# A change to a kernel

A Trainium2 kernel in raw Bass. Each change is traced through the code before it is run; then its result is given, and at the end why.

## The inputs

From the reference program:

~~~python
D_MODEL = 2048
BATCH = 1
SEQ = 256
DEPTH = 2
NORM_EPS = 1e-6
BLOCK = 128
LRU_WIDTH = 1024
LRU_BLOCKS = 8
LRU_BLOCK_DIM = LRU_WIDTH // LRU_BLOCKS
CONV_WIDTH = 4
LRU_C = 8.0
SWA_Q_HEADS = 16
SWA_KV_HEADS = 2
SWA_HEAD_DIM = 64
SWA_GROUP = SWA_Q_HEADS // SWA_KV_HEADS
SWA_WIDTH = SWA_Q_HEADS * SWA_HEAD_DIM
SWA_KV_WIDTH = SWA_KV_HEADS * SWA_HEAD_DIM
WINDOW = 128
EVEN_SPLITS = [LRU_WIDTH, LRU_WIDTH, SWA_WIDTH, SWA_KV_WIDTH, SWA_KV_WIDTH, SWA_WIDTH]
EVEN_IN = sum(EVEN_SPLITS)
EVEN_MIX = LRU_WIDTH + SWA_WIDTH
MLA_HEADS = 8
MLA_Q_RANK = 768
MLA_KV_RANK = 512
MLA_NOPE = 128
MLA_ROPE = 64
MLA_V = 128
MLA_WIDTH = MLA_HEADS * MLA_V
ROPE_THETA = 10000.0
DIFF_HEADS = 8
DIFF_QK = 64
DIFF_V = 2 * DIFF_QK
DIFF_QK_WIDTH = DIFF_HEADS * 2 * DIFF_QK
DIFF_WIDTH = DIFF_HEADS * DIFF_V
DIFF_LAYER_IDX = 1
DIFF_LAMBDA_INIT = 0.8 - 0.6 * math.exp(-0.3 * DIFF_LAYER_IDX)
ODD_IN = sum(ODD_SPLITS)
ODD_MIX = MLA_WIDTH + DIFF_WIDTH
GRID_W = 64
CTX_LEN = 256
def setup_inputs(seed=0):
    out = dict(first_inputs(seed))
    for name, value in second_inputs(seed + 1).items():
        if name != "x":
            out[name + "_2"] = value
    return out
def setup_inputs(seed=0):
    import zlib
    import numpy as np
    out = dict(_drawn_inputs(seed))
    spreads = {}
    factors = {'l0_gate_x_b': 8.0,
     'l0_gate_a_b': 8.0,
     'l0_sinks': 6.919,
     'l1_q_norm': 8.0,
     'l1_kv_norm': 8.0,
     'l1_lambda_q2': 4.414,
     'l1_lambda_k2': 3.03,
     'l1_subln': 4.736,
     'norm_w_2': 4.799,
     'final_norm_w_2': 2.816}
    for name, (base, spread) in spreads.items():
        noise = np.random.default_rng([zlib.crc32(name.encode()), seed]).standard_normal(out[name].shape)
        drawn = base * np.exp(spread * noise) if base else spread * noise
        out[name] = __import__('jax').numpy.asarray(drawn.astype(out[name].dtype))
    for name, factor in factors.items():
        out[name] = (out[name] * factor).astype(out[name].dtype)
    return out
~~~

## The kernel

This version passes the check below. Parts that the changes do not touch are left out, as marked.

~~~python
from contextlib import ExitStack
import numpy as np
import concourse.bass as bass
from concourse import mybir
F32 = mybir.dt.float32
F32R = mybir.dt.float32r
ALU = mybir.AluOpType
ACT = mybir.ActivationFunctionType
AX = mybir.AxisListType.X
ds = bass.ds
P = 128
T = 256
TT = T // P
D = 2048
KT = D // P
EPS = 1e-6
N_PARAM, N_MISC = (7, 7), 7
RING = 4
SLOT = 1152
LRU_W = 1024
SWA_Q, SWA_KV, SWA_D = 1024, 128, 64
C_K = 2 * LRU_W + SWA_Q
C_V = C_K + SWA_KV
C_G = C_V + SWA_KV
Q_RANK, KV_RANK, ROPE_D = 768, 512, 64
CQ_T, CKV_T = Q_RANK // P, KV_RANK // P
C_MG = Q_RANK + KV_RANK + ROPE_D
C_DIFF = C_MG + 1024
MLA_SCALE = float(192) ** -0.5
LAMBDA_INIT = 0.8 - 0.6 * float(np.exp(-0.3))
RET_H = 8
K_SCALE = float(128) ** -0.5
NEG = -1.0e30
STAGES = [("lru", 4, 8), ("kv", 1, 8), ("swa", 4, 8), ("out0", 4, 8),
          ("cq", 3, 8), ("diff", 4, 16), ("mla", 4, 8), ("out1", 4, 8),
          ("ret", 8, 16), ("four", 8, 8), ("out2", 4, 16), ("conv", 16, 16), ("out3", 4, 16)]
DMAS = {"lru": 2, "kv": 5, "swa": 2, "out0": 1, "cq": 1, "diff": 1, "mla": 1, "out1": 1,
        "ret": 2, "four": 2, "out2": 1, "conv": 1, "out3": 1}
COUNT = {s: n for s, n, _ in STAGES}
PIECES = {s: p for s, _, p in STAGES}
BANKS = {"diff": (0, 1, 2, 3), "mla": (2, 4, 0, 1, 3), "ret": (0, 2, 1, 3, 4), "conv": (0, 1, 2, 3)}
BANKS = {s: BANKS.get(s, (0, 1)) for s, _, _ in STAGES}
PAIRS = {"lru": ((0, 1), (2, 3)), "swa": ((2, 3), (0, 1)), "cq": ((0, 1), (2, 3)), "four": ((2, 3), (0, 1)),
         "out0": ((2, 3), (0, 1)), "out1": ((2, 3), (0, 1)), "out2": ((2, 3), (0, 1)), "out3": ((0, 1), (2, 3))}
FULLS = {s: 0 if s == "mla" else len(b) - 1 for s, b in BANKS.items()}
PIECE0, BANK0, FULL0, LAND0 = {}, {}, {}, {}
_g = _b = _f = _l = 0
for _s, _n, _p in STAGES:
    PIECE0[_s], BANK0[_s], FULL0[_s], LAND0[_s] = _g, _b, _f, _l
    _g, _b, _f = _g + _n * _p, _b + _n * len(BANKS[_s]), _f + _n * FULLS[_s]
    _l += _n * _p // RING * 16 * DMAS[_s]
ADA_RING, ADA_N, ADA_K = 4, 512, D // P
_units = [("swa", i, (0, 1, 5, 6)) for i in range(4)] + [("out0", i, range(8)) for i in (1, 2, 3)]
_units += [("cq", i, range(8)) for i in (1, 2)] + [("diff", i, (0, 1, 2, 3, 4, 9, 10, 11, 12, 13)) for i in range(4)]
_units += [("mla", i, (4, 5, 5, 6, 6, 7)) for i in (1, 2, 3)]
_units += [("out1", 0, (1, 3, 3, 4, 4, 5)), ("out1", 1, range(8))]
ADA_AT, ADA_SUM = {}, {}
_where = [(s, i, p) for s, i, ps in _units for p in ps]
for _n, _at in enumerate(_where):
    ADA_AT[_at] = ADA_AT.get(_at, ()) + (_n,)
_first = [(s, i) for s in ("swa", "out0", "cq", "diff", "mla", "out1") for i in range(COUNT[s])]
for _n in range(8):
# ... lines 63 to 69 stand in the diff
LOOPS["conv"] = [(0, 1), (1, 2), (2, 5), (5, 6), (6, 9), (9, 16)]
G_L0, G_L1, G_MOD, CONV_W, CONV_B, GX_B, GA_B, LAM = (
    (0, 0), (0, 16), (0, 32), (0, 64), (0, 96), (0, 104), (0, 112), (0, 120))
ADA_B, G_Q, G_KV, G_SUB, C_X = (1, 0), (1, 96), (1, 102), (1, 106), (1, 107)
CONV3_W, C_CTX = (2, 0), (2, 96)
def constants():
    f = np.float32
    ident = np.eye(P, dtype=f)
    i = np.arange(P)[:, None]
    j = np.arange(P)[None, :]
    causal = np.where(j <= i, 0.0, NEG).astype(f)
    before = np.where(j > i, 0.0, NEG).astype(f)
    zero = np.zeros((P, P), f)
    band = np.concatenate([causal, before, causal], 1)
    full = np.concatenate([causal, zero, causal], 1)
    pos = np.arange(T, dtype=f)
    def rotation(half):
        m = np.zeros((P, P), f)
        for d in range(half):
            m[half + d, d] = -1.0
            m[d, half + d] = 1.0
        return m
    def tables(ang):
        c, s = np.cos(ang).astype(f), np.sin(ang).astype(f)
        return np.concatenate([c, c], 0), np.concatenate([s, s], 0)
    freq = (f(10000.0) ** (-np.arange(32, dtype=f) / f(32))).astype(f)
    cos64, sin64 = tables((pos[None, :] * freq[:, None]).astype(f))
    rot = rotation(32)
    rot[64:, 64:] = rot[:64, :64]
    first = np.concatenate([ident, band, full, np.concatenate([cos64, cos64], 0),
                            np.concatenate([sin64, sin64], 0), rot], 1)
    inv = (f(10000.0) ** (-np.arange(32, dtype=f) / f(32))).astype(f)
    row = (np.arange(T) // 64).astype(f)
    col = (np.arange(T) % 64).astype(f)
    cos128, sin128 = tables(np.concatenate([row[None] * inv[:, None], col[None] * inv[:, None]], 0).astype(f))
    k = np.arange(T)
    ang = 2 * np.pi * ((k[:, None] * k[None, :]) % T) / T
    dc, dsn = (np.cos(ang) / 16).astype(f), (np.sin(ang) / 16).astype(f)
    cs = np.concatenate([dc, dsn], 1).reshape(2, P, 2 * T).transpose(1, 0, 2).reshape(P, -1)
    even, odd = dc[P:].copy(), -dsn[P:]
    even[0] *= 0.5
    odd[0] = dc[0]
    ns = np.concatenate([even, odd], 1)
    rel = (k[None, :] - k[:, None]).astype(f).reshape(2, P, T).transpose(1, 0, 2).reshape(P, -1)
    up = np.broadcast_to(pos + 1, (P, T))
    down = np.broadcast_to(T - pos, (P, T))
    left = np.concatenate([(T - 1 - k).reshape(2, P).T, k.reshape(2, P).T], 1).astype(f)
    second = np.concatenate([cs, ns, np.maximum(rel, 0), np.maximum(-rel, 0), cos128, sin128,
                             rotation(64), up, down, left], 1)
    return np.ascontiguousarray(first, dtype=f), np.ascontiguousarray(second, dtype=f)
def build(nc, d, out, stop_after=None):
    ctx = ExitStack()
    with ctx:
        phase = [ctx]
        def sb(name, shape, dt=F32):
            return phase[0].enter_context(nc.sbuf_tensor(name, shape, dt))
        sems = {}
        def sem(name):
            sems[name] = ctx.enter_context(nc.semaphore(name))
            return sems[name]
# ... lines 130 to 132 left out
        x = sb("x_res", [P, TT, D])
# ... lines 134 to 155 left out
        ada_ring = sb("ada_ring", [P, ADA_RING, ADA_N])
        acc_x = sb("acc_x", [P, 2, ADA_N])
        acc_c = sb("acc_c", [P, 2, ADA_N])
# ... lines 159 to 170 left out
        acc_x2 = sb("acc_x2", [P, ADA_N])
# ... lines 172 to 194 left out
        ada_ring2 = y[:, 16 * T:24 * T].rearrange("p (r n) -> p r n", r=ADA_RING)
        ada_ring3 = const_b[:, 1536:3584].rearrange("p (r n) -> p r n", r=ADA_RING)
# ... lines 197 to 220 left out
        s_au = sem("ada_piece_used")
        s_aps = sem("ada_cols_in_psum")
        s_acol = sem("ada_cols_read")
# ... lines 224 to 226 left out
        s_ctx = sem("ctx_landed")
        s_gain = sem("gain_landed")
        s_inv = sem("last_root_ready")
        s_first = sem("first_tokens_scaled")
        s_second = sem("last_tokens_scaled")
        s_out = sem("out_stored")
        s_set = sem("cleared")
        s_pps = sem("params_in_psum")
        s_pc = sem("params_ready")
        s_pe_ = sem("setup_exp")
        s_dec = sem("decay_logs")
        s_stw = sem("state_weights")
        s_n = {k: sem(f"norm_{k}") for k in ("sum", "mean", "root", "diag", "rows", "rows_sb", "psum", "tile", "hi", "lo")}
        s_added = sem("residual_added")
        s_fin = sem("tokens_scaled")
        s_yh = sem("mix_hi")
        s_yl = sem("mix_lo")
        s_gbias = sem("gate_bias_landed")
        S = {}
        for stage, names in {
            "lru": ("conv", "gates", "gate", "tanh", "sig", "y"),
            "swa": ("gate", "scores", "max", "exp", "prob", "probT", "probT_sb", "o", "y"),
            "cq": ("squares", "sums", "mean", "root", "gained", "hi", "lo"),
            "diff": ("gate", "scores", "max", "exp", "prob", "probT", "probT_sb", "o", "sq", "sum", "mean", "root", "y"),
            "mla": ("gate", "rot", "rope", "scores", "max", "exp", "prob", "probT", "probT_sb", "o", "y"),
            "ret": ("gate", "arg", "tables", "rot", "rope", "state", "state_sb", "scaled", "scores", "decayed",
                    "o", "sq", "mean", "root", "tok", "tokT", "y"),
            "four": ("gate", "folded", "cols", "cols_sb", "rows", "rows_sb", "o", "y"),
            "conv": ("prod", "turned", "y"),
        }.items():
            S[stage] = {k: sem(f"{stage}_{k}") for k in names}
        block = ctx.enter_context(nc.Block())
        order = [s for s, _, _ in STAGES]
        last = order if stop_after is None else order[:order.index(stop_after) + 1]
        def wanted(stage):
            return stage in last
        def stage_loop(eng, stage, unit, post, before):
            for first, end in LOOPS.get(stage, [(0, 1), (1, COUNT[stage])]):
                if end == first:
                    continue
                if end == first + 1:
                    unit(first, (lambda p: post(p, first - 1)) if first else before, first)
                else:
                    with eng.Fori(first, end) as i:
                        unit(i, lambda p: post(p, i - 1), first)
        def nothing(p):
            pass
        def squeezed(post, i):
            def hook(p):
                post(2 * p, i)
                post(2 * p + 1, i)
            return hook
        def placed(steps):
            def hook(p):
                for step in steps.get(p, ()):
                    step()
            return hook
        NORM_BANKS = {0: 0, 1: 8, 3: 16, 4: 24, 5: 32}
        def ada_steps(stage, first, i, p):
            if (stage, first, p) in ADA_AT:
# ... lines 287 to 299 stand in the diff
                at = (7, 10, 13) if stage == "diff" else (6, 3, 6) if stage == "cq" else (7, 5, 7)
                return n, 4 * n, at[0], acc_x[:, n % 2, :], acc_c[:, n % 2, :], at[1], at[2], None
# ... lines 302 to 309 stand in the diff
        FOURS = [(4 * q, 4) for q in range(4)]
        GROUPS = {"out0": FOURS, "out1": [FOURS[0], FOURS[2], FOURS[3], FOURS[1]]}
        GROUPS["out2"] = GROUPS["out3"] = [(2 * q, 2) for q in range(8)] + [(KT + f, n) for f, n in FOURS]
        MIX0 = {"out0": 0, "out1": 4, "out2": 8, "out3": 20}
        def out_cols(i):
            return i * -512 + (D - 512)
        NORM_OF = {"lru": 0, "cq": 1, "ret": 4, "conv": 5}
        def out_pair(stage, p):
            return (0, 1, 4, 5, 6, 7, 2, 3)[p] if stage == "out1" else p
        @block.sync
        def _(sp):
            for t in range(TT):
                sp.dma_start(x[:, t, :], d["x"][0, t * P:(t + 1) * P, :]).then_inc(s_x[t], 16)
            def two_blocks(t, src):
                return lambda r: r[:, 512 * t:512 * t + 512].rearrange("p (s n) -> p s n", s=2), src
            def sources(stage, i, p):
                if stage == "lru":
                    w = d["l0_w_in"][:, 0:2 * LRU_W].rearrange("(t p) (s n) -> p t s n", p=P, s=2)
                    return [two_blocks(t, w[:, 2 * p + t, :, ds(256 * i, 256)]) for t in range(2)]
                if stage == "kv":
                    w = d["l0_w_in"].rearrange("(t p) n -> p t n", p=P)
                    kk = w[:, 2 * p:2 * p + 2, C_K:C_K + SWA_KV].rearrange("p t (g n) -> p t g n", g=2)
                    def dup(t, n):
                        return lambda r: r[:, t * 384:t * 384 + 256].rearrange("p (g u n) -> p g u n", g=2, u=2)\
                            [:, :, n, :]
                    return [(dup(t, n), kk[:, t, :, :]) for t in range(2) for n in range(2)] + [
                        (lambda r: r[:, 0:768].rearrange("p (t c) -> p t c", t=2)[:, :, 256:384],
                         w[:, 2 * p:2 * p + 2, C_V:C_V + SWA_KV])]
                if stage == "swa":
                    w = d["l0_w_in"].rearrange("(t p) n -> p t n", p=P)
                    def part(n):
                        return lambda r: r[:, 0:1024].rearrange("p (t s n) -> p t s n", t=2, s=2)[:, :, n, :]
                    return [(part(0), w[:, 2 * p:2 * p + 2, ds(256 * i + 2 * LRU_W, 256)]),
                            (part(1), w[:, 2 * p:2 * p + 2, ds(256 * i + C_G, 256)])]
                if stage in ("out0", "out1", "out2", "out3"):
                    name = {"out0": "l0_w_out", "out1": "l1_w_out", "out2": "ev_w_out_2", "out3": "od_w_out_2"}[stage]
                    w = d[name]
                    if len(w.shape) == 3:
                        w = w.rearrange("o k n -> (o k) n")
                    w = w.rearrange("(t p) n -> p t n", p=P)
                    return [(lambda r: r[:, 0:1024].rearrange("p (t n) -> p t n", t=2),
                             w[:, 2 * out_pair(stage, p):2 * out_pair(stage, p) + 2, ds(out_cols(i), 512)])]
                if stage == "cq":
                    w = d["l1_w_in"].rearrange("(t p) n -> p t n", p=P)
                    n = 320 if isinstance(i, int) and i == 2 else 512
                    return [(lambda r: r[:, 0:2 * n].rearrange("p (t n) -> p t n", t=2),
                             w[:, 2 * p:2 * p + 2, ds(512 * i, n)])]
                if stage == "diff":
                    w = d["l1_w_in"][:, C_DIFF:C_DIFF + 4096].rearrange("(t p) (s n) -> p t s n", p=P, s=4)
                    return [(lambda r: r[:, 0:1024].rearrange("p (s n) -> p s n", s=4), w[:, p, :, ds(256 * i, 256)])]
                if stage == "mla":
                    if p < 4:
                        w = d["l1_w_in"].rearrange("(t p) n -> p t n", p=P)
                        return [(lambda r: r[:, 0:1024].rearrange("p (t n) -> p t n", t=4),
                                 w[:, 4 * p:4 * p + 4, ds(256 * i + C_MG, 256)])]
                    if p < 6:
                        w = d["l1_w_ukv"].rearrange("(t p) n -> p t n", p=P)
                        return [(lambda r: r[:, 0:1024].rearrange("p (t n) -> p t n", t=2),
                                 w[:, 2 * (p - 4):2 * (p - 4) + 2, ds(512 * i, 512)])]
                    w = d["l1_w_uq"].rearrange("(t p) n -> p t n", p=P)
                    return [(lambda r: r[:, 0:1152].rearrange("p (t n) -> p t n", t=3),
                             w[:, 3 * (p - 6):3 * (p - 6) + 3, ds(384 * i, 384)])]
                if stage == "ret":
                    w = d["ev_w_in_2"].rearrange("o (t p) n -> p (o t) n", p=P)
                    qk = w[:, :, 0:2048].rearrange("p t (s n) -> p t s n", s=2)
                    vg = w[:, :, 2048:6144].rearrange("p t (s n) -> p t s n", s=2)
                    return [(lambda r: r[:, 0:256].rearrange("p (s n) -> p s n", s=2), qk[:, p, :, ds(128 * i, 128)]),
                            (lambda r: r[:, 256:768].rearrange("p (s n) -> p s n", s=2), vg[:, p, :, ds(256 * i, 256)])]
                if stage == "four":
                    w = d["ev_w_in_2"].rearrange("o (t p) n -> p (o t) n", p=P)[:, :, 6144:10240]\
                        .rearrange("p t (s n) -> p t s n", s=2)
                    return [two_blocks(t, w[:, 2 * p + t, :, ds(256 * i, 256)]) for t in range(2)]
                w = d["od_w_in_2"].rearrange("o (t p) (s n) -> p (o t) s n", p=P, s=4)
                return [(lambda r: r[:, 0:1024].rearrange("p (s n) -> p s n", s=4), w[:, p, :, ds(256 * i, 256)])]
            def load_ada(stage, i, a, k):
# ... lines 385 to 392 stand in the diff
            def unit(stage):
                def load(i, hook, first=0):
                    for p in range(PIECES[stage]):
                        g = PIECE0[stage] + PIECES[stage] * i + p
                        pieces = sources(stage, i, p)
                        if not isinstance(g, int) or g >= RING:
                            sp.wait_ge(s_lo, g - (RING - 1))
                        for dst, src in pieces:
                            sp.dma_start(dst(w_raw[:, p % RING, :]), src).then_inc(s_w[p % RING], 16)
                        for a, k in ada_steps(stage, first, i, p):
                            if stage == "ret" and first == 0 and k == 0:
                                sp.wait_ge(s_n["psum"], NORM_BANKS[3] + 8)
                            if stage == "four" and first == 1 and k == 0:
                                sp.wait_ge(S["ret"]["o"], COUNT["ret"])
                            load_ada(stage, i, a, k)
                return load
            for stage in last:
                stage_loop(sp, stage, unit(stage), lambda p, i: None, nothing)
            if stop_after is None:
                for h in range(2):
                    for t in range(TT):
                        sp.wait_ge((s_first, s_second)[t], h + 1)
                        sp.dma_start(out[0, t * P:(t + 1) * P, h * D // 2:(h + 1) * D // 2],
                                     x[:, t, h * D // 2:(h + 1) * D // 2]).then_inc(s_out, 16)
                sp.wait_ge(s_out, 16 * 2 * TT)
        def view(ap, *dims):
            names = " ".join("abc"[:len(dims)])
            return ap.rearrange(f"p ({names}) -> p {names}", **dict(zip("abc", dims)))
        def norm_scratch(k):
            scratch, n = (scr_a, 4) if k < 2 else (scr_b, 8)
            return (view(scratch[:, 0:512 * n], n, 512), view(scratch[:, 512 * n:512 * n + 256], TT, P),
                    scratch[:, 512 * n + 256:512 * n + 512])
        lru_x = view(scr_a[:, 0:518], 2, 259)
        lru_xc, lru_g, lru_gi, lru_gr, lru_r, lru_u, lru_sg = (
            scr_a[:, 518 + 512 * n:1030 + 512 * n] for n in range(7))
        gate_w = scr_a[:, 4102:4614].rearrange("p (b w n) -> p b w n", b=2, w=2)
        swa_q, swa_g = scr_a[:, 0:512], scr_a[:, 512:1024]
        swa_k, swa_v = scr_a[:, 1024:1280], view(scr_a[:, 1280:1408], TT, 64)
        swa_s, swa_t = scr_a[:, 1408:2944], scr_a[:, 2944:4480]
        at_q, at_k, at_v, at_g = (scr_a[:, 512 * n:512 * n + 512] for n in range(4))
        dif_s, dif_t = scr_a[:, 2048:3584], scr_a[:, 3584:4352]
        dif_o, dif_sq, dif_r = scr_a[:, 2048:2560], scr_a[:, 2560:3072], scr_a[:, 3072:3584]
        cq_r = view(scr_a[:, 3584:4096], 2, T)
        cq_sq = view(y[:, 0:(CQ_T + CKV_T) * T], CQ_T + CKV_T, T)
        mla_s, mla_t = scr_a[:, 2048:2816], scr_a[:, 2816:3584]
        mla_qr0, mla_qr = scr_a[:, 3584:3840], scr_a[:, 4096:4352]
        ret_qk, ret_tmp, _, _, ret_kc, ret_vc, ret_S, ret_D, ret_xi = (
            scr_b[:, 512 * n:512 * n + 512] for n in range(9))
        ret_vg = view(scr_b[:, 1024:2048], TT, 2 * T)
        ret_sq, ret_tok = ret_kc, ret_vc
        four_u, four_g = scr_b[:, 0:512], scr_b[:, 512:1024]
        four_c, four_f = view(scr_b[:, 1024:1536], 2, T), view(scr_b[:, 2048:2560], 2, T)
        four_e, four_o = view(scr_b[:, 1536:1792], 2, P), view(scr_b[:, 1792:2048], 2, P)
        conv_gc, conv_prod = view(scr_b[:, 0:1024], TT, 512), view(scr_b[:, 1024:2048], TT, 512)
        conv_y = scr_b[:, 2048:2560]
        gate_rows = scr_b[:, 2560:4608]
        out_t = view(scr_b[:, 0:1024], TT, 512)
        def pcol(which, n, width=1):
            tile, first = which
            return pc[:, tile, ds(first + n, width)]
        def landed(eng, stage, i, p):
            per = 16 * DMAS[stage]
            eng.wait_ge(s_w[p % RING], LAND0[stage] + per * (i * (PIECES[stage] // RING) + p // RING + 1))
        def width(stage, i):
            return {"kv": 768, "ret": 768, "mla": None}.get(stage, 1024)
# ... lines 458 to 492 left out
        def mix_dst(stage, kt):
            if stage == "out0" and kt < 8:
                return cn, kt
            second = stage in ("out2", "out3") and not (isinstance(kt, int) and kt >= KT)
            return (act2, kt) if second else (act, kt % KT)
        @block.gpsimd
        def _(pool):
# ... lines 500 to 516 left out
            if wanted("ret"):
# ... lines 518 to 520 left out
                pool.wait_ge(s_acol, ADA_RET)
                pool.dma_start(const_b[:, :], d["const_b"]).then_inc(s_cb, 16)
            if wanted("four"):
# ... lines 524 to 527 left out
                pool.dma_start(gate_rows, d["ada_b_2"][0, 2 * D:3 * D].partition_broadcast(P)).then_inc(s_gbias, 16)
# ... lines 529 to 532 left out
            if wanted("conv"):
                pool.wait_ge(s_n["lo"], NORM_BANKS[5] + 8)
                pool.dma_start(gate_rows, d["ada_b_2"][1, 2 * D:3 * D].partition_broadcast(P)).then_inc(s_gbias, 16)
# ... lines 536 to 539 left out
        def _(sc):
# ... lines 541 to 554 left out
            def norm_sums(k, src, ready):
                for t in range(TT):
                    ready(t)
                    nc.scalar.drain()
                    last = nc.scalar.activation(scr_a[:, 0:D] if k == 0 else junk, src[:, t, :], ACT.Square,
# ... lines 560 to 581 left out
            def out_sums(stage):
                def added(i):
# ... lines 584 to 586 left out
                    else:
                        sc.wait_ge(s_added, (0 if stage == "out2" else COUNT["out2"]) + i + 1)
# ... lines 589 to 912 left out
                        mix("out1", p - 6)
                stage_loop(sc, "mla", split("mla"), mla_and_mix, squeezed(diff, COUNT["diff"] - 1))
            if wanted("out1"):
                n = COUNT["mla"] - 1
                post1, sums1 = out_sums("out1")
                stage_loop(sc, "out1", split("out1"), post1, placed({
                    0: mixes("out1", 2),
                    2: [step(mla, 2, n), step(mla, 4, n)],
                    5: [step(mla, 6, n)],
                    6: [y_ready("mla"), *mixes("out1", 3)]}))
            if wanted("ret"):
                stage_loop(sc, "ret", split("ret"), ret, placed({
                    **norm_steps([second_block], 4, act, shift(ada_x, 0)), 0: [context_root], 10: [decay_to_end], 14: [lambda: sc.wait_ge(s_stw, 2)]}))
            if wanted("four"):
                def four_and_mix(p, i):
                    four(p, i)
                    if p == 5:
                        sc.wait_ge(S["ret"]["y"], COUNT["ret"] + 1)
                        mix_pair(i)
                stage_loop(sc, "four", split("four"), four_and_mix, squeezed(ret, COUNT["ret"] - 1))
            if wanted("out2"):
                n = COUNT["four"] - 1
                post2, sums2 = out_sums("out2")
                stage_loop(sc, "out2", split("out2"), post2, placed({
                    1: [lambda: mix_pair(KT // 2 - 1), step(four, 2, n)],
                    3: [step(four, 4, n), projections_through("out2"), *mixes("out2", 8, 9)],
                    4: mixes("out2", 10),
                    5: [step(four, 6, n)],
                    7: [y_ready("four"), *mixes("out2", 11)]}))
            if wanted("conv"):
                def conv_and_mix(p, i):
                    conv(p, i)
                    if p == 10:
                        mix_pair(i - 8)
                split("conv")(0, placed(after_out(5, sums2, shift(ada_x, 48))))
                with sc.Fori(1, 9) as i:
                    split("conv")(i, lambda p: conv(p, i - 1))
                with sc.Fori(9, COUNT["conv"]) as i:
                    split("conv")(i, lambda p: conv_and_mix(p, i - 1))
            if wanted("out3"):
                n = COUNT["conv"] - 1
                post3, sums3 = out_sums("out3")
                stage_loop(sc, "out3", split("out3"), post3, placed({
                    1: [lambda: mix_pair(KT // 2 - 1)],
                    2: [step(conv, 2, n), projections_through("out3"), *mixes("out3", 8, 9)],
                    4: mixes("out3", 10),
                    8: [y_ready("conv"), *mixes("out3", 11)]}))
                sums3()
                norm_root(6)
                sc.wait_ge(s_inv, 1)
                for h in range(2):
                    half = slice(h * D // 2, (h + 1) * D // 2)
                    copy(x[:, 0, half], gained[:, 0, half], scale=stat[:, 3, 0:1]).then_inc(s_first, 1)
        @block.vector
        def _(ve):
            drain = nc.vector.drain
            tt = nc.vector.tensor_tensor
            stt = nc.vector.scalar_tensor_tensor
            ts = nc.vector.tensor_scalar
            def ada_column(stage, group):
# ... lines 973 to 979 stand in the diff
                r = tt(ada_x[:, ds(first, 4)], PS[:, bank, 500:504], pcol(ADA_B, first, 4), ALU.add)
                if c is not None:
# ... lines 982 to 988 stand in the diff
                    sums = ((1, acc_c[:, n, :]), (0, acc_x[:, n, :]))
                ve.wait_ge(s_aw[k % ADA_RING], (a - k) * 4 + 16 * (k // ADA_RING + 1))
                w = ada_ring_of(stage)[:, k % ADA_RING, :]
                for c, acc in sums:
                    cond = silu_c[:, c, k:k + 1]
                    if k == 0:
                        last = ts(acc, w, cond, None, ALU.mult)
                    else:
                        last = stt(acc, w, cond, acc, ALU.mult, ALU.add)
                last.then_inc(s_au, 1)
                drain()
            def split(stage):
                def run(i, hook, first=0):
                    for p in range(PIECES[stage]):
                        g = pieces_before(stage, i) + p
                        ve.wait_ge(s_hi, g + 1)
                        for dst, src in layouts(stage, i, p):
                            last = tt(dst(w_lo[:, p % RING, :]), src(w_raw[:, p % RING, :]),
                                      dst(w_hi[:, p % RING, :]).bitcast(F32), ALU.subtract)
                        last.then_inc(s_lo, 1)
                        hook(p)
                        group = ada_group(stage, first, i)
                        if group and p == group[6]:
                            ada_column(stage, group)
                        for a, k in ada_steps(stage, first, i, p):
                            ada_step(stage, a, k)
                return run
            def root(k):
                ve.wait_ge(s_n["sum"], SUMS[k] + 1)
                if k in (1, 2, 5, 6):
                    nc.vector.tensor_reduce(stat[:, 0, :], parts[:, :, :], AX, ALU.add)
                    drain()
                ts(stat[:, 1, :], stat[:, 0, :], 1.0 / D, EPS, ALU.mult, ALU.add).then_inc(s_n["mean"], 1)
                ve.wait_ge(s_n["root"], SUMS[k] + 1)
                nc.vector.reciprocal(stat[:, 3, :], stat[:, 2, :])
                drain()
                tt(stat[:, 2, :], stat[:, 3, :], stat[:, 3, :], ALU.mult)
                drain()
                tt(stat[:, 2, :], stat[:, 2, :], stat[:, 1, :], ALU.mult)
                drain()
                ts(stat[:, 2, :], stat[:, 2, :], -0.5, 1.5, ALU.mult, ALU.add)
                drain()
                tt(stat[:, 3, :], stat[:, 3, :], stat[:, 2, :], ALU.mult)
                drain()
            def diagonals(k):
                diag = norm_scratch(k)[1]
                for t in range(TT):
                    last = ts(diag[:, t, :], ident[:, :], stat[:, 3, t:t + 1], None, ALU.mult)
                last.then_inc(s_n["diag"], 1)
            def tiles(k, gain, bias, order):
                buffers, _, roots = norm_scratch(k)
                for n in order:
                    tmp = buffers[:, n % buffers.shape[1], :]
                    ve.wait_ge(s_n["psum"], NORM_BANKS[k] + (7 if n < 7 else 8))
                    for h in range(2):
                        f, dst, src = 2 * n + h, tmp[:, h * T:(h + 1) * T], PS[:, n, h * T:(h + 1) * T]
                        if k == 3:
                            last = ts(dst, src, gain(f), bias(f), ALU.mult, ALU.add)
                        else:
                            last = stt(dst, src, gain(f), roots, ALU.mult, ALU.mult)
# ... lines 1049 to 1339 left out
                ve.sem_inc(S["conv"][name], 1)
# ... lines 1341 to 1428 left out
            def last_block():
                add2(2, COUNT["out2"] - 1)
# ... lines 1431 to 1439 left out
            steps = {p: [lambda p=p: normed(*norm0, (0, 1) if p == 0 else (p + 1,))] for p in range(7)}
            split("lru")(0, placed({**steps, 5: [*steps[5], lambda_sums], 6: [*steps[6], clear_history]}))
# ... lines 1442 to 1485 left out
            if wanted("four"):
                def four_and_mix(p, i):
                    four(p, i)
                    if p == 5:
                        mix_pair("out2", i)
                stage_loop(ve, "four", split("four"), four_and_mix, squeezed(ret, COUNT["ret"] - 1))
            if wanted("out2"):
                add2 = out_of("out2")
                stage_loop(ve, "out2", split("out2"), add2, placed({
                    0: [step(four, 0, COUNT["four"] - 1)],
                    1: [lambda: mix_pair("out2", KT // 2 - 1)],
                    3: mixes("out2", 8, 9),
                    4: mixes("out2", 10),
                    7: [step(four, 7, COUNT["four"] - 1), *mixes("out2", 11)]}))
# ... lines 1500 to 1504 left out
                split("conv")(0, placed(norm_steps(last_block, *norm5)))
# ... lines 1506 to 1508 left out
            if wanted("out3"):
# ... lines 1510 to 1519 left out
                for h in range(2):
                    half = slice(h * D // 2, (h + 1) * D // 2)
                    ts(x[:, 1, half], gained[:, 1, half], stat[:, 3, 1:2], None, ALU.mult).then_inc(s_second, 1)
        @block.tensor
        def _(te):
# ... lines 1525 to 1546 left out
            def enter(stage, i, n):
                v = bank_count(stage, i - 1, n) if not isinstance(i, int) or i > 0 else BANK0[stage]
                if stage in PAIRS:
                    first = {"lru": (0, 0), "swa": (bank_count("lru", 3, n), BANK0["swa"]),
# ... lines 1551 to 1553 left out
                             "out2": (bank_count("four", 6, n), bank_count("four", 7, n)),
# ... lines 1555 to 1690 left out
            def ada_sums(group):
                n, _, bank, x_sum, c_sum, _, _, row = group
                te.wait_ge(s_au, ADA_K * (n + 1))
# ... lines 1694 to 1879 left out
            def ret(p, i):
                s = S["ret"]
                if p == 1:
                    te.wait_ge(s_free, all_left("ret", i))
                    te.wait_ge(s["y"], i + 1)
                    mm(bank(5), rot128, ret_qk, start=True, stop=True, skip_group_check=True).then_inc(s["rot"], 1)
                    kc, vc = view(ret_kc, 4, P), halves(ret_vc)
                    for n in range(2):
                        for t in range(TT):
                            r = mm(half(6, n), kc[:, 2 * n + t, :], vc[:, t, :], start=t == 0, stop=t == TT - 1,
                                   skip_group_check=True)
                    r.then_inc(s["state"], 1)
                if p == 5:
                    te.wait_ge(s["rope"], i + 1)
                    te.wait_ge(s_acol, i + ADA_RET + 1)
                    for j in range(TT):
                        r = mm(half(7, j), ret_qk[:, T + j * P:T + (j + 1) * P], ret_qk[:, 0:T], start=True, stop=True,
                               skip_group_check=True)
                    r.then_inc(s["scores"], 1)
                if p == 7:
                    te.wait_ge(s["decayed"], i + 1)
                    te.wait_ge(s["scaled"], i + 1)
                    te.wait_ge(s["state_sb"], i + 1)
                    sd, xi = halves(ret_tmp), halves(ret_xi)
                    for t in range(TT):
                        at = slice(t * P, (t + 1) * P)
                        terms = [(sd[:, j, at], ret_vg[:, j, 0:T]) for j in range(TT)]
                        terms += [(xi[:, n, at], ret_S[:, n * T:(n + 1) * T]) for n in range(2)]
                        for m, (a, b) in enumerate(terms):
                            r = mm(half(5, t), a, b, start=m == 0, stop=m == 3, skip_group_check=True)
                    r.then_inc(s["o"], 1)
                if p == 12:
                    te.wait_ge(s["tok"], i + 1)
                    for e in range(2):
                        for t in range(TT):
                            r = nc.tensor.transpose(PS[:, 6, e * T + t * P:e * T + (t + 1) * P],
                                                    halves(ret_tok)[:, t, e * P:(e + 1) * P], ident[:, :])
                    r.then_inc(s["tokT"], 1)
            def four(p, i):
                s = S["four"]
                if p == 0:
                    te.wait_ge(s["y"], i + 1)
                if p == 1:
                    te.wait_ge(s["folded"], i + 1)
                    te.wait_ge(s["y"], i + 1)
                    u = halves(four_u)
                    for n, (part, first) in enumerate(((four_e, 0), (four_o, T))):
                        for c in range(2):
                            r = mm(PS[:, 4 + n, 0:T], part[:, c, :], dft[:, c, first:first + T], start=c == 0,
                                   stop=n == 0 and c == 1, skip_group_check=True)
                    for c in range(2):
                        r = mm(PS[0:1, 5, 0:T], u[:, c, 0:1], dft[:, c, 0:T], start=False, stop=c == 1,
                               skip_group_check=True)
                    r.then_inc(s["cols"], 1)
                if p == 3:
                    te.wait_ge(s["cols_sb"], i + 1)
                    for e in range(2):
                        for n in range(2):
                            r = mm(half(6, e), four_c[:, n, e * P:(e + 1) * P], dft_fold[:, n, :], start=n == 0,
                                   stop=n == 1, skip_group_check=True)
# ... lines 1940 to 1947 stand in the diff
                            r = mm(half(7, e), fno[:, c, e * P:(e + 1) * P], four_f[:, c, :], start=c == 0,
                                   stop=c == 1, skip_group_check=True)
                    r.then_inc(s["o"], 1)
            def conv(p, i):
                s = S["conv"]
                if p == 3:
                    te.wait_ge(s["prod"], i + 2)
                    te.wait_ge(s["y"], i + 1)
                    for part in range(2):
                        for t in range(TT):
                            for q in range(2):
                                c = part * T + q * P
                                r = nc.tensor.transpose(PS[:, 4 + part, q * T + t * P:q * T + (t + 1) * P],
                                                        conv_prod[:, t, c:c + P], ident[:, :])
                    r.then_inc(s["turned"], 1)
            def none(p, i):
                pass
            te.wait_ge(s_set, 1)
            te.wait_ge(s_ident, 16)
            def first_columns():
                te.wait_ge(s_par[0], 16 * N_PARAM[0])
                nc.tensor.transpose(PS[:, 7, T:T + P], prow[:, 0, :], ident[:, :]).then_inc(s_pps, 1)
            def other_columns():
                te.wait_ge(s_par[1], 16 * N_PARAM[1])
                for t in range(2):
                    r = nc.tensor.transpose(PS[:, 7, t * P:(t + 1) * P], prow[:, 1 + t, :], ident[:, :])
                r.then_inc(s_pps, 1)
            def step(post, n, i):
                return lambda: post(n, i)
            norm(0, x, lambda: [te.wait_ge(s_x[t], 16) for t in range(TT)], first_columns)
            stage_loop(te, "lru", run("lru"), lru, placed({7: [other_columns]}))
            if wanted("kv"):
                run("kv")(0, lambda p: lru(p, COUNT["lru"] - 1))
                stage_loop(te, "swa", run("swa"), swa, kv)
            if wanted("out0"):
                n = COUNT["swa"] - 1
                swa(0, n)
                stage_loop(te, "out0", run("out0"), none, placed({2: [step(swa, 4, n)], 4: [step(swa, 6, n)]}))
            if wanted("cq"):
                def first_columns():
                    te.wait_ge(s_free, all_left("out0", 2))
                    te.wait_ge(s_acol, 2)
                norm(1, x, first_columns, lambda: te.wait_ge(s_free, BANK0["cq"]))
                run("cq")(0, nothing, 0)
                run("cq")(1, nothing, 1)
                run("cq")(2, nothing, 2)
            if wanted("diff"):
                stage_loop(te, "diff", run("diff"), diff, cq_end)
                stage_loop(te, "mla", run("mla"), mla, squeezed(diff, COUNT["diff"] - 1))
            if wanted("out1"):
                n = COUNT["mla"] - 1
                te.wait_ge(s_acol, 6)
                mla(0, n)
                mla(1, n)
                stage_loop(te, "out1", run("out1"), none, placed({2: [step(mla, 4, n)], 4: [step(mla, 6, n)]}))
            if wanted("ret"):
                def context():
                    te.wait_ge(s_ctx, 16)
                    te.wait_ge(s_acol, ADA_RET)
                def tokens_scaled():
# ... lines 2008 to 2013 left out
            if wanted("out2"):
                n = COUNT["four"] - 1
                stage_loop(te, "out2", run("out2"), none, placed({
                    1: [step(four, 1, n)], 3: [step(four, 3, n)], 5: [step(four, 5, n)]}))
            if wanted("conv"):
                def first_columns():
                    te.wait_ge(s_added, COUNT["out2"] - 1)
                    te.wait_ge(s_acol, ADA_CONV)
                norm(5, x, first_columns, lambda: te.wait_ge(s_added, COUNT["out2"]))
# ... lines 2023 to 2031 left out
def kernel(**inputs):
# ... lines 2033 to 2039 left out
    out = nc.dram_tensor("out_0", (1, T, D), F32, kind="ExternalOutput").ap()
# ... lines 2041 to 2043 left out
~~~

## The check

Each version is built for the chip and then run in the instruction-level simulator with its race detector on. The run must end, and the outputs must be finite and agree with the reference within bounds. A version can fail by a data race, a semaphore race, a deadlock, NaN or inf, wrong values, a read of memory that it has not written, or a refusal by the build. The simulator fills memory that was never written with NaN and refuses most reads of bytes that still belong to an earlier tile.

## Change 1, to the kernel above

~~~diff
--- before.py
+++ after.py
@@ -63,7 +63,6 @@
     _s, _i, _p = _where[ADA_K * (_n + 1) - 1]
     ADA_SUM[_first[_first.index((_s, _i)) + 1]] = _n
 SIXTEENTHS = {2: (0,), 3: (1, 2), 4: (3,), 5: (4, 5), **{p: (p,) for p in range(6, 16)}}
-EIGHTHS = {2: (0, 1), 3: (2, 3, 4), 4: (5, 6, 7), 5: (8, 9, 10), 6: (11, 12, 13), 7: (14, 15)}
 ADA_RET, ADA_FOUR, ADA_CONV, ADA_END = 8, 16, 20, 24
 LOOPS = {s: [(i, i + 1) for i in range(COUNT[s])] for s in ("lru", "swa", "out0", "cq", "diff", "mla", "out1", "four",
                                                                 "out2", "out3")}
@@ -287,13 +286,14 @@
                 return [(a, a % ADA_K) for a in ADA_AT[stage, first, p]]
             if stage == "ret":
                 return [(ADA_K * (i + ADA_RET) + q, q) for q in SIXTEENTHS.get(p, ())]
-            if stage == "four" and 1 <= first < 5:
-                return [(ADA_K * (i - 1 + ADA_FOUR) + q, q) for q in EIGHTHS.get(p, ())]
+            if stage == "four" and first >= 1 or stage == "out2" and first == 0 and p < 8:
+                n = 8 * (i - 1 if stage == "four" else COUNT["four"] - 1) + p
+                return [(ADA_K * ADA_FOUR + n, n % ADA_K)]
             if stage == "conv" and 1 <= first < 5:
                 return [(ADA_K * (i - 1 + ADA_CONV) + q, q) for q in SIXTEENTHS.get(p, ())]
             return []
         def ada_ring_of(stage):
-            return {"ret": ada_ring2, "four": ada_ring3, "conv": ada_ring3}.get(stage, ada_ring)
+            return {"ret": ada_ring2, "four": ada_ring3, "out2": ada_ring3, "conv": ada_ring3}.get(stage, ada_ring)
         def ada_group(stage, first, i):
             if (stage, first) in ADA_SUM:
                 n = ADA_SUM[stage, first]
@@ -302,8 +302,9 @@
             if stage == "ret" and first > 0 or stage == "four" and first == 0:
                 n = i - 1 if stage == "ret" else COUNT["ret"] - 1
                 return n + ADA_RET, 4 * n + 48, 7, acc_x2, None, 0, 2, None
-            if stage == "four" and 2 <= first < 6:
-                return i - 2 + ADA_FOUR, None, 7, acc_x2, None, 1, 2, i - 2
+            if stage == "four" and first in (3, 5, 7) or stage == "out2" and first == 1:
+                n = (i - 3) // 2 if stage == "four" else 3
+                return n + ADA_FOUR, None, 7, acc_x2, None, 1, 2, 3 - n
             if stage == "conv" and 2 <= first < 6:
                 return i - 2 + ADA_CONV, None, 7, acc_x2, None, 0, 2, i - 2
             return None
@@ -385,8 +386,11 @@
                 if not isinstance(a, int) or a >= ADA_RING:
                     sp.wait_ge(s_au, a - (ADA_RING - 1))
                 layer = 1 if stage in ("ret", "conv") else 0
-                first = {"ret": i * ADA_N, "four": (i - 1) * ADA_N + 2 * D, "conv": (i - 1) * ADA_N + 2 * D}
-                first = first[stage] if stage in first else a // ADA_K * ADA_N
+                if stage in ("four", "out2"):
+                    first = 3 * D - ADA_N * (a // ADA_K - ADA_FOUR + 1)
+                else:
+                    first = {"ret": i * ADA_N, "conv": (i - 1) * ADA_N + 2 * D}
+                    first = first[stage] if stage in first else a // ADA_K * ADA_N
                 w = d["ada_w_2"].rearrange("l (t p) n -> p l t n", p=P)
                 sp.dma_start(ada_ring_of(stage)[:, k % ADA_RING, :], w[:, layer, k, ds(first, ADA_N)])\
                     .then_inc(s_aw[k % ADA_RING], 16)
@@ -973,7 +977,7 @@
                 n, first, bank, _, c, _, _, row = group
                 ve.wait_ge(s_aps, n + 1)
                 if row is not None:
-                    ve.wait_ge(s_gbias, 16 if stage == "four" else 32)
+                    ve.wait_ge(s_gbias, 32 if stage == "conv" else 16)
                     rows = gate_rows[:, ds(row * ADA_N, ADA_N)]
                     tt(rows, PS[:, bank, :], rows, ALU.add).then_inc(s_acol, 1)
                     return
@@ -982,7 +986,7 @@
                     r = tt(ada_c[:, ds(first, 4)], PS[:, bank, 504:508], pcol(ADA_B, first, 4), ALU.add)
                 r.then_inc(s_acol, 1)
             def ada_step(stage, a, k):
-                if stage in ("ret", "four", "conv"):
+                if stage in ("ret", "four", "out2", "conv"):
                     sums = ((0, acc_x2[:, :]),)
                 else:
                     n = a // ADA_K % 2
@@ -1940,8 +1944,8 @@
                     r.then_inc(s["rows"], 1)
                 if p == 5:
                     te.wait_ge(s["rows_sb"], i + 1)
-                    if 2 <= i < 6:
-                        te.wait_ge(s_acol, i - 2 + ADA_FOUR + 1)
+                    if i in (3, 5, 7):
+                        te.wait_ge(s_acol, (i - 3) // 2 + ADA_FOUR + 1)
                     te.wait_ge(s_fno, 16 * i + 16)
                     for e in range(2):
                         for c in range(2):
~~~

### Trace

1. The diff, hunk by hunk:
 - `EIGHTHS` is removed.
 - `ada_steps`: "four" units 1..7 and "out2" unit 0 (p<8) each give one step per piece, `n = 8*(i-1)+p`, or `56+p` in "out2". `ada_ring_of` maps "out2" to `ada_ring3` (const_b columns 1536..3583).
 - `ada_group`: the column sums move to "four" units 3, 5, 7 and "out2" unit 1. They use bank 7, `acc_x2`, PE piece 1, DVE piece 2 and row `3 - n`.
 - `load_ada`: the ada_w_2 columns become `3 * D - ADA_N * (a // ADA_K - ADA_FOUR + 1)`.
 - `ada_column`: the `s_gbias` threshold is 32 for "conv" and 16 otherwise.
 - `ada_step`: "out2" joins the users of `acc_x2`.
 - PE `four`, p==5: the `s_acol` wait is made for i in (3, 5, 7).

2. Removed name. `EIGHTHS` was read only in the replaced return, as far as the printed lines show. "four" and "out2" are listed in LOOPS as single units, so `i` and `first` are equal Python integers, and the new integer arithmetic and tuple test are legal.

3. Numbering. Unit 1 p=0 gives a=256, k=0; unit 2 p=7 gives a=271, k=15; unit 4 p=3 gives n=27, a=283, k=11; unit 7 p=7 gives a=311; "out2" unit 0 p=7 gives a=319, k=15. "ret" ends at 7*16+128+15=255 and "conv" starts at 16*20=320. The sequence has no gap.

4. Ring semaphores. DVE waits for `(a - k) * 4 + 16 * (k // ADA_RING + 1)`. At a=256 that is 1024+16; sixteen earlier groups put 64 each on every slot, so the count agrees. At a=283, k=11, slot 3, it is 272*4+48=1136, which is 17*64+48. SP issues load a after `s_au >= a - 3`, so a-4 has been consumed and its landing waited for. Two loads of one slot are therefore never in flight together, which is what the Trainium skill's page on DMA asks for a shared semaphore.

5. Does the earlier start of the ring clobber const_b? At unit 1 p=0, `first == 1 and k == 0` still holds, so SP waits for `S["ret"]["o"]` at 8. The last "ret" matmul at p==7 is run by `squeezed` in piece 3 of "four" unit 0, whose pieces SP has already issued. That matmul itself waits for `decayed`, `scaled` and `state_sb`. The DFT tables occupy columns 0..1535, below the ring. No cycle appears.

6. Columns and rows. Group 16 loads from 3D-512 and goes to row 3; group 19 loads from 3D-2048=2D and goes to row 0. `out_cols(0)` is 1536, row 3, and `out_cols(3)` is 0. Each row agrees with its weights. Group 19 is added in "out2" unit 1 piece 2. Unit 3's output addition is run later, as `add2(2, COUNT["out2"] - 1)` in "conv" unit 0 shows. The bias threshold 16 is met by the first `gate_rows` DMA and 32 by the second.

7. Accumulator hand-over. Is `acc_x2` read by PE before DVE starts the next group? DVE's `split` orders each piece as: subtract, `hook(p)`, `ada_column` if `p == group[6]`, then `ada_step`. The step at k==0 is `last = ts(acc, w, cond, None, ALU.mult)`, an overwrite. The only wait in `ada_step` is on `s_aw`. The wait that tells DVE that PE has finished is `ve.wait_ge(s_aps, n + 1)` in `ada_column`, at piece 2.
 In the old schedule the steps of a unit began at piece 2, right after that wait in the same piece. `SIXTEENTHS` keeps that shape for "ret" and "conv".

8. New schedule, first hand-over, unit 3 of "four". Group 16 ended at unit 2 p=7 with `s_au` at 272.
 - DVE piece 0: `ada_step` with n=16, a=272, k=0 overwrites `acc_x2`. `ada_column` does not run, as 0 is not 2.
 - DVE piece 1: a=273, k=1, `stt` updates `acc_x2`.
 - DVE piece 2: waits for `s_aps >= 17`, then adds bank 7 into row 3.
 - PE: `ada_sums` waits only for `te.wait_ge(s_au, ADA_K * (n + 1))`, that is 272, and takes `x_sum = acc_x2` as its input; its group field for PE is piece 1.
 Two DVE writes thus lie between the sum's completion and the wait that should follow PE's read.

9. Could something else order them? The load of a=272 needs `s_au >= 269` and, for its weight piece, `s_lo`, both DVE's own counts. Nothing there waits for PE's sum. DVE piece 0 also waits for `s_hi`; reuse of a weight slot reaches back four pieces, to unit 2, so it can wait at most for PE's use of those, not for unit 3 piece 1.
 In the other direction, PE may have seen `s_lo` for unit 3 piece 1, which DVE raises after the k==0 step, so that overwrite may come first. The k==1 write follows that increment and raises `s_au` to 274, while PE asks for 272. The exact call site of `ada_sums` and DVE's `four` hook are in left-out lines. If the hook happens to order k==1 after the read, the k==0 overwrite has either come before it, giving a wrong sum, or stays unordered with it.

10. The engines run independently, and the Trainium skill's architecture overview says that unsynchronised concurrent access to the same memory is a hazard. A PE read of `acc_x2` and DVE writes of the same 512 columns at k=0 and k=1 are such a pair. The same occurs at unit 5 (a=288, 289 against group 17) and unit 7 (a=304, 305 against group 18). At "out2" unit 1 no step follows, so group 19 is safe.

11. Values. If the overwrite comes first, group 16's gate sum is replaced by the first product or two of group 17, so row 3 would be wrong too. That is the same fault seen later.

12. Bank 7. PE writes the sum in piece 1 of unit 3; the previous reader of bank 7 is behind `te.wait_ge(s["y"], i + 1)` at p==0. For "out2" unit 1, `s_au >= 320` follows DVE's last `four` step, which stands in the piece 7 hook before a=319. The p==5 matmul in unit 3 carries i=2, which the new `i in (3, 5, 7)` does not cover. The old wait for i=2 asked only for 17, reached one unit earlier, so it did not cover that unit's own column either. Piece 5's product order on PE is left out, so this is not decided and the verdict does not need it.

13. Weighing. Numbering, ring, columns and rows close. The fault met first is the read of `acc_x2` by PE in unit 3 of "four", with DVE's k=0 and k=1 writes of the next group not held behind `s_aps`. It follows from program order on every schedule, and with the race detector on it should be reported before any output is compared. Wrong gate values are the second possibility, should hidden waits order the accesses. The forecast is a data race on `acc_x2`.

Verdict before the run: it fails with a data race (chance of passing: 4 in 100).

### Result

The version failed with a data race.

~~~text
RaceCondition: Single-core race (core 0)
READ(acc_x2) without proper synchronization with prior op WRITE(acc_x2) which is DVE instruction #1412, but this READ is only synchronized with DVE instructions through #1409.
Prior Instruction I-7667 : DVE TensorScalarPtr wait:S[ada_landed0]>=1104 out=[dt.float32@acc_x2_set:[[512, 128], [1, 512]]] in=[dt.float32@const_b_set+1536:[[3716, 128], [1, 512]], dt.float32@silu_c_set:[[32, 128], [1, 1]]] op0=AluOpType.mult reverse0=False op1=AluOpType.bypass reverse1=False apply_transpose=False is_tensor_scalar_addr=False is_scalar_tensor_tensor=False is_tensor_tensor_scan=False negate_second_output=False  update:S[ada_piece_used]++1
Current Instruction I-17191 :  PE Matmult wait:S[ada_piece_used]>=272 out=[dt.float32@banks_set+3584:[[4096, 128], [1, 512]]] in=[dt.float32@acc_x2_set:[[512, 128], [1, 512]], dt.float32@ones_set:[[128, 128], [1, 128]]] start_tensor_calc=True stop_tensor_calc=True tile_size=(128, 128) tile_position=(0, 0)  update:S[ada_cols_in_psum]++1
~~~

## Trying a fix

Steps 7 and 8 found this fault. DVE #1412, with `ada_landed0` at 1104, is the k=0 write of a=272; PE's sum waits only for `ada_piece_used` at 272. Starting the steps at piece 2 puts every k=0 behind the `s_aps` wait.

~~~diff
--- before.py
+++ after.py
@@ -287,6 +287,6 @@
             if stage == "ret":
                 return [(ADA_K * (i + ADA_RET) + q, q) for q in SIXTEENTHS.get(p, ())]
-            if stage == "four" and first >= 1 or stage == "out2" and first == 0 and p < 8:
-                n = 8 * (i - 1 if stage == "four" else COUNT["four"] - 1) + p
+            if stage == "four" and 8 * first + p >= 10 or stage == "out2" and first == 0 and p < 10:
+                n = 8 * (i - 1 if stage == "four" else COUNT["four"] - 1) + p - 2
                 return [(ADA_K * ADA_FOUR + n, n % ADA_K)]
             if stage == "conv" and 1 <= first < 5:
~~~

The 64 steps still come one per piece, from "four" unit 1 piece 2 to "out2" unit 0 piece 9. Each group ends in piece 1, and `ada_column` precedes the next k=0 in piece 2. PE's piece 1 sum now needs DVE's step of that piece, which follows its `s_lo`. A deadlock would need a left-out DVE hook in piece 1 that waits for PE; the printed calls at 0 and 7 make that unlikely. Chance of passing: 85 in 100.

The patched version passed the check.

The pass confirms that shifting the steps orders the next group's writes behind PE's read; the patched version was not run on a chip. The patch cures the fault. It gives up the start at piece 0 and spreads two steps more into "out2". "Each group ends in piece 1" is wrong for group 19, which ends in "out2" unit 0 piece 9. `if i in (3, 5, 7)` could be mended: that product runs one unit later.

## Why change 1 failed

The rule comes from the code: a group's k=0 step overwrites `acc_x2`, so it must follow PE's sum of the previous group. Before the change `EIGHTHS`, whose first key is 2, placed it after `ada_column` in the same piece. A chip could be harmed: the Trainium skill's architecture overview says engines synchronize only through semaphores, so PE may read a partly or wholly overwritten sum. That was not run.

The trace in hindsight. The forecast was right. Step 8 decided it, by setting the k=0 overwrite at piece 0 against the `s_aps` wait at piece 2.

Step 9 rested partly on left-out lines (the call site and DVE's hook) and left open whether the k=0 overwrite is ordered with the read. The message settles this: it is not. It names the k=0 write; the k=1 pair in steps 8 and 10, the repeats at units 5 and 7, and step 11's wrong values are not shown by it.

Step 12's doubt about bank 7 stays undecided from the printed code. The patched version keeps `i in (3, 5, 7)` and passed the check.

To carry over. When accumulation steps are respread over pieces, compare the piece of each group's first overwrite with the piece where that engine waits for the previous group's reader. A reader's wait for the old group's count does not hold back the next write.
